# A change to a kernel

A Trainium2 kernel in raw Bass for eight cores. Each change is traced through the code before it is run; then its result is given, and at the end why.

## The inputs

From the reference program:

~~~python
D_MODEL = 1024
BATCH = 1
SEQ = 1024
DEPTH = 1
N_MEM = 256
MLSTM_HEADS = 4
MLSTM_HEAD_DIM = D_MODEL // 8
SB_HEADS = 4
SB_HEAD_DIM = D_MODEL // 16
MEM_HEADS = 4
MEM_HEAD_DIM = D_MODEL // 16
D_MLSTM = MLSTM_HEADS * MLSTM_HEAD_DIM
D_SB = SB_HEADS * SB_HEAD_DIM
D_MEMX = MEM_HEADS * MEM_HEAD_DIM
D_MIX = D_MLSTM + D_SB + D_MEMX
CONV_WIDTH = 4
CHUNK = 128
Q_BLOCK = 128
EPS = 1e-6
SPLIT_SIZES = (D_MLSTM,) * 5 + (MLSTM_HEADS, MLSTM_HEADS) + (D_SB,) * 4 + (D_MEMX,) * 2
D_IN = sum(SPLIT_SIZES)
kernel_name = "hybrid_mlstm_stickbreak_memxattn_layer"
_drawn_inputs = setup_inputs
def setup_inputs(seed: int = 0) -> dict:
    key = jax.random.key(seed)
    ks = jax.random.split(key, 16)
    f32 = jnp.float32
    nrm = lambda k, s: jax.random.normal(k, s, f32)
    return {
        "x": nrm(ks[0], (BATCH, SEQ, D_MODEL)),
        "mem": nrm(ks[1], (BATCH, N_MEM, D_MODEL)),
        "g_pre": 1.0 + 0.05 * nrm(ks[2], (D_MODEL,)),
        "w_in": nrm(ks[3], (D_MODEL, D_IN)) * D_MODEL ** -0.5,
        "conv_w": nrm(ks[4], (CONV_WIDTH, 2 * D_MLSTM)) * CONV_WIDTH ** -0.5,
        "conv_b": 0.01 * nrm(ks[5], (2 * D_MLSTM,)),
        "i_bias": 0.1 * nrm(ks[6], (MLSTM_HEADS,)),
        "f_bias": jnp.linspace(3.0, 6.0, MLSTM_HEADS, dtype=f32) + 0.1 * nrm(ks[7], (MLSTM_HEADS,)),
        "g_mlstm_head": 1.0 + 0.05 * nrm(ks[8], (D_MLSTM,)),
        "g_sb_head": 1.0 + 0.05 * nrm(ks[9], (D_SB,)),
        "g_mem_head": 1.0 + 0.05 * nrm(ks[10], (D_MEMX,)),
        "g_mem": 1.0 + 0.05 * nrm(ks[11], (D_MODEL,)),
        "w_mem_kv": nrm(ks[12], (D_MODEL, 2 * D_MEMX)) * D_MODEL ** -0.5,
        "w_out": nrm(ks[13], (D_MIX, D_MODEL)) * D_MIX ** -0.5,
        "g_post": 1.0 + 0.05 * nrm(ks[14], (D_MODEL,)),
    }
def setup_inputs(seed=0):
    import zlib
    import numpy as np
    out = dict(_drawn_inputs(seed))
    spreads = {}
    factors = {'conv_b': 21.575,
     'i_bias': 200.0,
     'g_mlstm_head': 15.199,
     'g_sb_head': 4.649,
     'g_mem_head': 4.639,
     'g_mem': 3.259}
    for name, (base, spread) in spreads.items():
        noise = np.random.default_rng([zlib.crc32(name.encode()), seed]).standard_normal(out[name].shape)
        drawn = base * np.exp(spread * noise) if base else spread * noise
        out[name] = __import__('jax').numpy.asarray(drawn.astype(out[name].dtype))
    for name, factor in factors.items():
        out[name] = (out[name] * factor).astype(out[name].dtype)
    return out
~~~

## The kernel

This version passes the check below. Parts that the changes do not touch are left out, as marked.

~~~python
from contextlib import ExitStack
import concourse.bass as bass
from concourse import mybir
ALU = mybir.AluOpType
ACT = mybir.ActivationFunctionType
AX_X = mybir.AxisListType.X
F32 = mybir.dt.float32
F32R = mybir.dt.float32r
BF16 = mybir.dt.bfloat16
NCORES = 8
P = 128
S = 1024
D = 1024
KT = D // P
NT = S // P
OWN = NT - 1
PRIOR = S - P
HALF = 512
NM = 256
H = 4
DH = 128
DA = 64
# ... lines 23 to 28 left out
C_QM, C_KM, C_VM, C_OM, C_ZM, C_IF = 0, 512, 1024, 1536, 2048, 2560
C_QS, C_KS, C_VS, C_ZS, C_QC, C_ZC = 2568, 2824, 3080, 3336, 3592, 3848
PT_CW, PT_CB, PT_GPRE, PT_GMEM, PT_GHEAD, N_PT = 0, 32, 40, 48, 56, 64
# ... lines 32 to 38 stand in the diff
PANEL_COL = {"k_s": C_KS, "q_s": C_QS, "q_c": C_QC, "k_m0": C_KM, "k_m1": C_KM + PW, "q_m0": C_QM, "q_m1": C_QM + PW,
# ... lines 40 to 46 stand in the diff
            "o_m0", "z_m0", "o_m1", "z_m1", "out2", "out3", "out0", "out1"]
LOW_POOL = ["v_s", "k_m0", "q_c", "v_m0", "q_m0", "k_m1", "q_m1", "z_c", "z_s", "v_m1", "o_m0", "z_m0", "o_m1",
            "z_m1", "out2", "out0", "out1"]
LOW_DVE = ["mem_k", "mem_v", "q_s", "out3"]
PIECE = 2
BANK = {"k_s00": 0, "k_s01": 1, "k_s10": 2, "k_s11": 3, "mem_k0": 0, "mem_k1": 1, "mem_v0": 2, "mem_v1": 3}
BANK |= {f"v_s{t}": t % 4 for t in range(NT)}
BANK |= {"q_sc": 0, "k_m00": 2, "k_m01": 3, "k_m10": 0, "k_m11": 1, "q_m0": 2, "q_m1": 3}
# ... lines 55 to 63 stand in the diff
WARM_UP = 10
LOW = 2 * KT
# ... lines 66 to 72 stand in the diff
        def sem(name):
            return ctx.enter_context(nc.semaphore(name))
        at = {"next": -(-nc.sbuf_base // 64) * 64}
        size = {F32: 4, F32R: 4, BF16: 2}
        def region(nbytes):
            base = at["next"]
            at["next"] = base + -(-nbytes // 64) * 64
            assert at["next"] <= nc.sbuf_top, (at["next"], nc.sbuf_top)
            return {"at": base, "end": at["next"], "base": base}
        def place(reg, name, shape, dt=F32):
            n = size[dt]
            for d in shape[1:]:
                n *= d
            t = nc.alloc_sbuf_tensor_at(name, shape, dt, offset=reg["at"])
            reg["at"] += -(-n // 64) * 64
            assert reg["at"] <= reg["end"], name
            return t
        def again(reg, skip=0):
# ... lines 91 to 98 stand in the diff
        ht = place(r_ht, "ht", [P, 2, KT, S], F32R)
        x_raw = place(again(r_ht, KT * S * 4), "x_raw", [P, KT, S])
        w_hi_of, w_lo_of, w_raw_of = {}, {}, {}
        def panel_at(home, reg, name, width=PW):
            n = KT * width * 4
            w_hi_of[home] = place(again(reg), f"{name}_hi", [P, KT, width], F32R)
            w_lo_of[home] = place(again(reg, n), f"{name}_lo", [P, KT, width], F32R)
# ... lines 106 to 112 stand in the diff
            return "VS" if name == "v_s" else HOME[name]
        def w_part(name, i):
            home = home_of(name)
# ... lines 116 to 122 left out
                n = int(home[1])
                return x_raw[:, :, PW * n:PW * n + PW]
            return w_raw_of[home][:, :, :]
# ... lines 126 to 132 stand in the diff
        xr_45 = place(again(r_k), "xr_45", [P, 2, D])
        k_s = place(again(r_k, 2 * S * 4), "k_s", [P, 2, S])
        ks_low = place(again(r_k, 2 * S * 4), "ks_low", [P, 2, S], F32R)
        q = again(r_k)
        yt_sc = [place(q, f"yt_sc_{part}", [P, H, P], F32R) for part in ("hi", "lo")]
        yt_m = [[place(q, f"yt_m{p}_{part}", [P, 2, P], F32R) for part in ("hi", "lo")] for p in range(2)]
        v_m = [place(again(r_v[p]), f"v_m_{p}", [P, NT, 2, VW]) for p in range(2)]
        xr_67 = place(again(r_v[0]), "xr_67", [P, 2, D])
        mraw = place(again(r_v[1]), "mraw", [P, 2, D])
        v_s = place(again(r_v[1]), "v_s", [P, NT, H * DA])
        q = again(r_v[0])
        pc, pc_t = (place(q, name, [P, S]) for name in ("pc", "pc_t"))
        q = again(r_v[0])
        x_own, gpost = place(q, "x_own", [P, D]), place(q, "gpost", [P, D])
        rs_bc = place(again(r_bc), "rs_bc", [P, S])
        result = place(again(r_bc), "result", [P, D])
# ... lines 149 to 152 left out
        og = place(again(r_q), "og", [P, H * P])
# ... lines 154 to 157 left out
        kw = place(again(r_kv), "kw", [P, 2, H, P])
        conv_in = place(again(r_kv), "conv_in", [P, S])
# ... lines 160 to 164 left out
        q = again(r_n)
# ... lines 166 to 173 left out
        q_twice = place(again(r_os), "q_twice", [P, H, 2, DA])
        r_gate = dict(r_c, base=r_c["at"])
        gates = place(r_c, "gates", [P, D])
        r_gate["end"] = r_c["at"]
        q = again(r_gate)
        q_c = place(q, "q_c", [P, 2, P])
# ... lines 180 to 191 left out
        qs_lo = place(again(r_sq), "qs_lo", [P, H, P], F32R)
# ... lines 193 to 196 left out
        pt = place(r_c, "pt", [P, N_PT])
# ... lines 198 to 217 left out
        s_par, s_gate, s_end, s_result, s_mt, s_mem = (sem(n) for n in (
            "s_par", "s_gate", "s_end", "s_result", "s_mt", "s_mem"))
        s_ks = [sem(f"s_ks{i}") for i in range(KT // 2)]
        s_xt = [sem(f"s_xt{i}") for i in range(KT)]
        s_x = [sem(f"s_x{i}") for i in range(3)]
        s_raw = {home: sem(f"s_raw_{home}") for home in ("S0", "S1", "S2", "T", "K", "H0", "H1", "H2")}
        ident_ready, consts_ready, warm_ready = sem("ident_ready"), sem("consts_ready"), sem("warm_ready")
        ks_hi, ks_lo, hi_done, lo_done, m_hi, m_lo = (sem(n) for n in (
            "ks_hi", "ks_lo", "hi_done", "lo_done", "m_hi", "m_lo"))
        sq_act, sq_dve, means_ready, factors_ready, bc_done, bc_ready = (sem(n) for n in (
            "sq_act", "sq_dve", "means_ready", "factors_ready", "bc_done", "bc_ready"))
# ... lines 229 to 234 left out
        pj_done = sem("pj_done")
# ... lines 236 to 244 left out
        cv_scaled, cv_first, cv_sum, cv_sig, cv_out = (sem(n) for n in (
            "cv_scaled", "cv_first", "cv_sum", "cv_sig", "cv_out"))
# ... lines 247 to 263 left out
        def release_of(name):
            return bank_free[BANK[name]], sum(BANK[n] == BANK[name] for n in GROUPS[:G[name] + 1])
        def conv_tile(kind, a):
            if kind == "k":
                return k_m[:, H - 1, :] if a in (1, 2) else conv_in[:, :], 0, k_m[:, a, :], H + a
            return q_in[:, a % 2, :], HALO, q_m[:, a, :], a
        def conv_no(kind, a):
            return CONV.index((kind, a)) + 1
        def head_part(t, h):
            return t[DA * (h % 2):DA * (h % 2) + DA]
        def keep_of(h):
            return sb_room[(0, 2, 0, 2)[h]]
        def share_of(h):
# ... lines 277 to 280 left out
        def _(sp):
            x3 = x.rearrange("(t p) d -> p t d", p=P)
            mem3 = mem.rearrange("(t p) d -> p t d", p=P)
            fetched = []
            def panel(name, after=()):
                assert name == PANELS[len(fetched)], name
                before = [n for n in fetched if HOME[n] == HOME[name]]
                fetched.append(name)
                if before and before[-1] in LAST_USE:
                    sp.wait_ge(pj_done, G[LAST_USE[before[-1]]] + 1)
                src = (w_mem[("mem_k", "mem_v").index(name)] if name in ("mem_k", "mem_v") else w_vs if name == "v_s"
                       else w_out[int(name[3])] if name[:3] == "out" else w_in[IN_PANELS.index(name)])
                sp.dma_start(w_raw(name), src).then_inc(s_raw[HOME[name]], 16)
            for n in range(KT // 2):
# ... lines 295 to 302 stand in the diff
                sp.dma_start(x_raw[:, ks, HALF:S], x_t[1][:, ks, :]).then_inc(s_xt[KT // 2 + n], 16)
# ... lines 304 to 319 stand in the diff
                sp.dma_start(head_part(k_stack, h + 1)[:, h, :].bitcast(F32),
                             head_part(ks_low, h)[:, h // 2, :].bitcast(F32)).then_inc(ks_moved[h], 16)
            panel("v_m0")
            panel("q_m0")
            panel("k_m1")
            panel("q_m1")
            sp.wait_ge(z_done, H)
            panel("z_c")
            sp.wait_ge(av_done, H)
# ... lines 329 to 334 left out
            sp.wait_ge(kv_done, len(ROUNDS))
            sp.wait_ge(n_done, 1)
            sp.dma_start(x_own[:, :], x[PRIOR:S, :]).then_inc(s_end, 16)
            sp.dma_start(gpost[:, :], bass.AP(g_post.tensor, 0, [[0, P], [1, D]])).then_inc(s_end, 16)
            panel("out2")
            panel("out3")
            sp.wait_ge(pj_done, G["v_m1_1"] + 1)
            panel("out0")
            sp.wait_ge(pj_done, G["v_m1_3"] + 1)
            panel("out1")
            for half in range(2):
                sp.wait_ge(res_ready, half + 1)
                cs = slice(HALF * half, HALF * half + HALF)
                sp.dma_start(out[:, cs], result[:, cs]).then_inc(s_result, 16)
            sp.wait_ge(s_result, 32)
        @block.gpsimd
        def _(pool):
# ... lines 352 to 373 left out
            def low(name):
                assert name == LOW_POOL[len(lowered)], name
                lowered.append(name)
                pool.wait_ge(w_hi, HI_ORDER.index(name) + 1)
# ... lines 378 to 382 left out
            low("v_s")
            low("k_m0")
            pool.wait_ge(bc_ready, 1)
            pool.wait_ge(ks_copied, 4)
            for m in range(2):
                for n in range(2):
                    ks = slice(HALF * n, HALF * n + HALF)
                    ins = pool.tensor_tensor(k_s[:, m, ks], k_s[:, m, ks], rs_bc[:, ks], ALU.mult)
                ins.then_inc(ks_scaled, 1)
            low("q_c")
# ... lines 393 to 398 left out
            low("v_m0")
            low("q_m0")
            low("k_m1")
            low("q_m1")
            low("z_c")
# ... lines 404 to 413 left out
        def _(pe):
            htp, mtp = (ht[:, 0], ht[:, 1]), (mt[:, 0], mt[:, 1])
            def wait_high(name):
                pe.wait_ge(w_hi, HI_ORDER.index(name) + 1)
            def wait_low(name):
                if name in LOW_DVE:
                    pe.wait_ge(w_lo_dve, LOW_DVE.index(name) + 1)
                else:
                    pe.wait_ge(w_lo, LOW_POOL.index(name) + 1)
            def open_group(name):
                before = [n for n in GROUPS[:G[name]] if BANK[n] == BANK[name]]
                if before:
                    pe.wait_ge(*release_of(before[-1]))
                return BANK[name]
            def product(dst, stat, move, passes, panel, first=0, end=3 * KT):
                for n in range(first, end):
                    i, j, k = passes[n]
                    if n == 0 and panel != "k_s":
                        wait_high(panel)
                    if n == LOW and panel != "k_s":
# ... lines 434 to 436 left out
            def features(name, panel, a, tok, first=0, end=3 * KT, src=htp):
                if first == 0:
                    open_group(name)
                last = product(bank(BANK[name], tok.stop - tok.start),
                               lambda i, k: w_part(panel, i)[:, k, P * a:P * a + P],
                               lambda j, k: src[j][:, k, tok], WEIGHTS_STAY, panel, first, end)
                if end == 3 * KT:
                    last.then_inc(pj_done, 1)
                return last
            def tokens(name, panels, t, src=htp):
                open_group(name)
                for a, panel in enumerate(panels):
                    n = VSW if panel == "v_s" else PW
                    last = product(bank(BANK[name], n, PW * a), lambda i, k: src[i][:, k, P * t:P * t + P],
                                   lambda j, k: w_part(panel, j)[:, k, 0:n], WEIGHTS_MOVE, panel)
                last.then_inc(pj_done, 1)
            def token_part(name, panel, t, part):
                if part == 0:
                    open_group(name)
                last = product(bank(BANK[name], PW), lambda i, k: htp[i][:, k, P * t:P * t + P],
                               lambda j, k: w_part(panel, j)[:, k, :], WEIGHTS_MOVE, panel, KT * part, KT * part + KT)
                if part == 2:
                    last.then_inc(pj_done, 1)
            pe.wait_ge(ident_ready, 1)
            for _ in range(WARM_UP):
                last = pe.matmul(bank(7, P), ident[:, :], ident[:, :], start=True, stop=True)
            last.then_inc(warm_ready, 1)
            for half in range(2):
                tok = slice(HALF * half, HALF * half + HALF)
                for n in range(KT // 2):
                    if half == 0:
                        pe.wait_ge(ks_hi, n + 1)
                    for k in (2 * n, 2 * n + 1):
                        pe.wait_ge(lo_done, KT * half + k + 1)
                        for a in range(2):
                            features(f"k_s{half}{a}", "k_s", a, tok, 2 * k, 2 * k + 2)
                    if n:
                        if half == 0:
                            pe.wait_ge(ks_lo, n)
                        for a in range(2):
                            features(f"k_s{half}{a}", "k_s", a, tok, LOW + 2 * n - 2, LOW + 2 * n)
                if half == 0:
                    pe.wait_ge(ks_lo, KT // 2)
                for a in range(2):
                    features(f"k_s{half}{a}", "k_s", a, tok, LOW + KT - 2)
            pe.wait_ge(m_lo, KT)
            for n in range(2):
                features(f"mem_k{n}", "mem_k", n, slice(0, NM), src=mtp)
            for t in range(2):
# ... lines 486 to 492 stand in the diff
                                         ident[:, :], start=True, stop=True)
                    last.then_inc(bc_done, 1)
            tokens("q_sc", ("q_s", "q_c"), OWN)
# ... lines 496 to 504 left out
            def key_part(a, half, part):
                features(f"k_m{a}{half}", f"k_m{a // 2}", a % 2, slice(HALF * half, HALF * half + HALF), KT * part,
                         KT * part + KT)
# ... lines 508 to 552 left out
            def sb_values(h):
# ... lines 554 to 556 left out
                for t in range(NT):
                    last = pe.matmul(bank(7, DA, DA * h), share_of(h)[:, P * t:P * t + P],
                                     v_s[:, t, DA * h:DA * h + DA], start=(t == 0), stop=(t == NT - 1))
                last.then_inc(av_done, 1)
            def own_queries(m):
                b, panel, a = open_group(f"q_m{m}"), f"q_m{m // 2}", m % 2
                tok = slice(PRIOR - HALO, S)
# ... lines 564 to 571 left out
                last.then_inc(pj_done, 1)
            def mem_scores():
# ... lines 574 to 576 left out
                for h in range(H):
                    last = pe.matmul(bank(4 + h % 2, NM, NM * (h // 2)), head_part(q_c, h)[:, h // 2, :],
# ... lines 579 to 590 left out
            def mem_values():
# ... lines 592 to 594 left out
                    for m in range(2):
                        last = pe.matmul(bank(7, DA, DA * (H + h)), pc_t[:, P * (2 * h + m):P * (2 * h + m) + P],
                                         v_c[:, m, DA * h:DA * h + DA], start=(m == 0), stop=(m == 1))
                last.then_inc(mem_sums_done, 1)
            def own_scores(p):
                for a in (2 * p, 2 * p + 1):
                    pe.wait_ge(cv_out, max(conv_no("k", a), conv_no("q", a)))
                if p == 0:
                    pe.wait_ge(t_copied, 2 * H)
                else:
                    pe.wait_ge(yt_high, 2)
                    pe.wait_ge(yt_low, 2)
                for n, h in enumerate((2 * p, 2 * p + 1)):
                    last = pe.matmul(bank(6, P, P * n), k_m[:, h, PRIOR:S], q_m[:, h, :], start=True, stop=True)
# ... lines 609 to 621 left out
            def turn_keys(p, r):
                n = len(ROUNDS) * p + r
                if n:
                    pe.wait_ge(kw_ready, n)
                else:
                    pe.wait_ge(k_ready, H)
                    pe.wait_ge(b_ready, H)
                for a in (2 * p, 2 * p + 1):
                    pe.wait_ge(cv_out, conv_no("k", a))
                for j, t in enumerate(ROUNDS[r]):
                    for i in range(2):
                        last = pe.transpose(bank(4, P, P * (2 * j + i)), k_m[:, 2 * p + i, P * t:P * t + P],
                                            ident[:, :])
                last.then_inc(kt_done, 1)
            def add_state(p, r):
# ... lines 637 to 641 left out
                for j, t in enumerate(ROUNDS[r]):
# ... lines 643 to 670 left out
            key_part(0, 0, 0)
            gate_sums()
            key_part(0, 0, 1)
            queries_turned()
            maxima_turned()
            key_part(0, 0, 2)
# ... lines 677 to 684 stand in the diff
            mem_turn(1)
            key_part(1, 0, 0)
            mem_values()
            sb_turn(0, 0)
            key_part(1, 0, 1)
            sb_turn(0, 1)
            key_part(1, 0, 2)
# ... lines 692 to 694 left out
            key_part(1, 1, 0)
            sb_turn(1, 1)
            key_part(1, 1, 1)
            sb_values(1)
            sb_scores(3)
            key_part(1, 1, 2)
# ... lines 701 to 705 left out
            def values(p, t):
                for part in range(3):
                    token_part(f"v_m{p}_{t}", f"v_m{p}", t, part)
            sb_turn(3, 0)
            values(0, OWN)
            sb_turn(3, 1)
            values(0, 0)
            sb_values(3)
            for t in range(1, OWN):
                values(0, t)
            own_queries(2)
            own_queries(3)
            key_part(2, 0, 0)
            turn_keys(0, 0)
            key_part(2, 0, 1)
            turn_keys(0, 1)
            add_state(0, 0)
            key_part(2, 0, 2)
            turn_keys(0, 2)
            add_state(0, 1)
            key_part(2, 1, 0)
# ... lines 727 to 729 left out
            key_part(2, 1, 1)
            own_values(0)
            add_state(0, 3)
            key_part(2, 1, 2)
            tokens("z_sc", ("z_s", "z_c"), OWN)
            inter(0)
            for half in range(2):
                for part in range(3):
# ... lines 738 to 746 stand in the diff
            add_state(1, 0)
            values(1, 4)
# ... lines 749 to 751 left out
            values(1, 5)
# ... lines 753 to 755 left out
            values(1, 6)
# ... lines 757 to 759 left out
            tokens_of = lambda a, panel, first, end: product(
                bank(BANK["oz1"], PW, PW * a), lambda i, k: htp[i][:, k, PRIOR:S],
# ... lines 762 to 765 left out
            tokens_of(1, "z_m1", 0, 3 * KT).then_inc(pj_done, 1)
            def y_part(k, i):
                return yt_sc[i][:, k - H, :] if k >= H else yt_m[k // 2][i][:, k % 2, :]
            def output_b(ks, first, last_of_all):
                for k in ks:
                    for n, (i, j) in enumerate(PASSES):
                        for a, panel in enumerate(("out2", "out3")):
                            ins = pe.matmul(bank(BANK["out_b"], PW, PW * a), y_part(k, i), w_part(panel, j)[:, k, :],
# ... lines 774 to 777 left out
            def output_a(ks, first, last_of_all):
                for k in ks:
                    for n, (i, j) in enumerate(PASSES):
                        ins = pe.matmul(bank(BANK["out_a"]), y_part(k, i), htp[j][:, k, 0:HALF],
# ... lines 782 to 797 left out
            output_b([2, 3], False, True).then_inc(pj_done, 1)
            output_a([2, 3], False, True).then_inc(pj_done, 1)
        @block.scalar
        def _(act):
# ... lines 802 to 807 stand in the diff
                assert name == HI_ORDER[len(raised)], name
                raised.append(name)
                act.wait_ge(s_raw[HOME[name]], 16 * sum(HOME[n] == HOME[name] and n != "k_s"
                                                        for n in PANELS[:PANELS.index(name) + 1]))
                func(w_part(name, 0), w_raw(name), ACT.Copy).then_inc(w_hi, 1)
            def x_high(half, n):
                tok = slice(HALF * half, HALF * half + HALF)
                act.wait_ge(s_xt[KT // 2 * half + n], 16)
                for k in (2 * n, 2 * n + 1):
                    func(ht[:, 0, k, tok], x_raw[:, k, tok], ACT.Copy, scale=pt[:, PT_GPRE + k:PT_GPRE + k + 1]
                         ).then_inc(hi_done, 1)
            def copy_group(name, dst, n, copied, count):
                act.wait_ge(pj_done, G[name] + 1)
                func(dst, bank(BANK[name], n), ACT.Copy).then_inc(copied, 1)
                act.wait_ge(copied, count)
                act.sem_inc(bank_free[BANK[name]], 1)
            def squares(src, t):
                chain(func(ps[:, 4 * HALF:6 * HALF], src, ACT.Square, accum_out=ssx[:, t:t + 1]))
                act.sem_inc(sq_act, 1)
            act.wait_ge(s_par, 16)
            for n in range(KT // 2):
                act.wait_ge(s_ks[n], 16)
                ks = slice(2 * n, 2 * n + 2)
                func(w_part("k_s", 0)[:, ks, :], w_raw("k_s")[:, ks, :], ACT.Copy).then_inc(ks_hi, 1)
# ... lines 832 to 834 left out
            high("mem_k")
            act.wait_ge(s_mt, 16)
            for k in range(KT):
                func(mt[:, 0, k, :], m_raw[:, k, :], ACT.Copy, scale=pt[:, PT_GMEM + k:PT_GMEM + k + 1]
                     ).then_inc(m_hi, 1)
            for a in range(2):
                copy_group(f"k_s0{a}", k_s[:, a, 0:HALF], HALF, ks_copied, a + 1)
# ... lines 842 to 861 stand in the diff
            high("k_m0")
            high("q_s")
# ... lines 864 to 866 left out
            high("q_c")
            for h in range(H):
                act.wait_ge(ks_scaled, h // 2 + 1)
                func(head_part(k_stack, h)[:, h, :], head_part(k_s, h)[:, h // 2, :], ACT.Copy).then_inc(ks_high, 1)
# ... lines 871 to 874 left out
            act.wait_ge(pj_done, G["q_sc"] + 1)
            b = BANK["q_sc"]
# ... lines 877 to 883 left out
            func(q_c[:, :, :].rearrange("p m t -> p (m t)"), bank(4, PW), ACT.Copy).then_inc(q_ready, 1)
            high("v_m0")
# ... lines 886 to 898 left out
            def conv_first(kind, a):
                src, first, dst, c = conv_tile(kind, a)
                act.wait_ge(cv_scaled, conv_no(kind, a))
                func(dst, src[:, first:], ACT.Identity, bias=pt[:, PT_CB + c:PT_CB + c + 1],
                     scale=pt[:, PT_CW + 3 * KT + c:PT_CW + 3 * KT + c + 1]).then_inc(cv_first, 1)
            def conv_sigmoid(kind, a):
                src, first, dst, c = conv_tile(kind, a)
                act.wait_ge(cv_sum, conv_no(kind, a))
                func(src[:, first:], dst, ACT.Sigmoid).then_inc(cv_sig, 1)
            z = ps[:, 4 * HALF:6 * HALF]
            def sb_keep(h):
                act.wait_ge(z_done, h + 1)
                if h >= 2:
# ... lines 912 to 917 left out
            def copy_values(p, n, t):
                name = f"v_m{p}_{t}"
                act.wait_ge(pj_done, G[name] + 1)
                func(v_m[p][:, t, :, 0:DH], bank(BANK[name], PW).rearrange("p (h e) -> p h e", h=2), ACT.Copy,
                     scale=rsx[:, t:t + 1]).then_inc(v_ready[p], 1)
                act.wait_ge(v_ready[p], n + 1)
                act.sem_inc(bank_free[BANK[name]], 1)
# ... lines 925 to 932 left out
            def turned_high(n, dst, width, first):
                act.wait_ge(yt_done, n)
                for m in range(width // P):
                    c = func(dst[0][:, m, :], bank(6, P, P * m), ACT.Copy,
                             scale=pt[:, PT_GHEAD + first + m:PT_GHEAD + first + m + 1])
# ... lines 938 to 943 left out
            high("q_m0")
            sb_beta(1)
            sb_keep(2)
            conv_first("k", 0)
            sb_beta(2)
            sb_keep(3)
            sb_beta(3)
# ... lines 951 to 973 stand in the diff
            conv_sigmoid("q", 2)
            conv_sigmoid("q", 3)
            high("o_m0")
            conv_first("k", 2)
            act.wait_ge(pj_done, G["z_sc"] + 1)
            func(gates[:, HALF:D], bank(BANK["z_sc"]), ACT.Sigmoid, scale=own_rs).then_inc(zsc_sig, 1)
            conv_sigmoid("k", 2)
            norm_factors(1, slice(0, 2 * H + 2))
            act.preload_act_table_set("sigmoid_and_others")
            high("z_m0")
            high("o_m1")
            conv_first("k", 3)
            copy_values(1, 0, V_ORDER[0])
            turned_high(1, yt_sc, HALF, H)
            copy_values(1, 1, V_ORDER[1])
            conv_sigmoid("k", 3)
            for n, t in enumerate(V_ORDER[2:4]):
                copy_values(1, n + 2, t)
            high("z_m1")
            def gate_sigmoid(p):
                act.wait_ge(pj_done, G[f"oz{p}"] + 1)
                if p:
                    act.wait_ge(z_gated, 1)
                func(og[:, :], bank(BANK[f"oz{p}"]), ACT.Sigmoid, scale=own_rs).then_inc(oz_sig, 1)
            gate_sigmoid(0)
            copy_values(1, 4, V_ORDER[4])
            high("out2")
            copy_values(1, 5, V_ORDER[5])
            high("out3")
            turned_high(2, yt_m[0], PW, 0)
            copy_values(1, 6, V_ORDER[6])
            high("out0")
            copy_values(1, 7, V_ORDER[7])
            high("out1")
# ... lines 1008 to 1010 left out
            act.wait_ge(pj_done, G["out_b"] + 1)
            func(bank(4), bank(BANK["out_b"]), ACT.Square, accum_out=sso[:, 0:1]).then_inc(out_squared, 1)
            act.wait_ge(pj_done, G["out_a"] + 1)
            func(bank(5), bank(BANK["out_a"]), ACT.Square, accum_out=sso[:, 1:2]).then_inc(out_squared, 1)
            act.wait_ge(out_squared, 2)
            act.wait_ge(means_ready, 4)
            chain(func(rso[:, :], sso[:, 1:2], ACT.Ln, scale=1.0 / D, bias=sso[:, 0:1]))
            func(rso[:, :], rso[:, :], ACT.Exp, scale=-0.5).then_inc(norms_ready, 1)
        @block.vector
        def _(dve):
            chain = Chain(dve, self_dve)
            def squares(src, t):
                chain(dve.scalar_tensor_tensor(out=ps[:, 6 * HALF:8 * HALF], in0=src, scalar=1.0, in1=src, op0=ALU.mult,
                                               op1=ALU.mult, accum_out=ssx[:, t:t + 1]))
                dve.sem_inc(sq_dve, 1)
            def x_low(half, n):
                tok = slice(HALF * half, HALF * half + HALF)
                for k in (2 * n, 2 * n + 1):
                    dve.wait_ge(hi_done, KT * half + k + 1)
                    dve.scalar_tensor_tensor(out=ht[:, 1, k, tok], in0=x_raw[:, k, tok],
                                             scalar=pt[:, PT_GPRE + k:PT_GPRE + k + 1],
# ... lines 1032 to 1034 left out
            def low(name):
                assert name == LOW_DVE[len(lowered)], name
                lowered.append(name)
                dve.wait_ge(w_hi, HI_ORDER.index(name) + 1)
                dve.tensor_tensor(w_part(name, 1), w_raw(name), w_part(name, 0).bitcast(F32), ALU.subtract
                                  ).then_inc(w_lo_dve, 1)
            dve.wait_ge(s_par, 16)
            for n in range(KT // 2):
# ... lines 1043 to 1045 left out
                dve.tensor_tensor(w_part("k_s", 1)[:, ks, :], w_raw("k_s")[:, ks, :],
                                  w_part("k_s", 0)[:, ks, :].bitcast(F32), ALU.subtract).then_inc(ks_lo, 1)
            for n in range(KT // 2):
                x_low(1, n)
            low("mem_k")
            for k in range(KT):
                dve.wait_ge(m_hi, k + 1)
                dve.scalar_tensor_tensor(out=mt[:, 1, k, :], in0=m_raw[:, k, :],
                                         scalar=pt[:, PT_GMEM + k:PT_GMEM + k + 1], in1=mt[:, 0, k, :].bitcast(F32),
                                         op0=ALU.mult, op1=ALU.subtract).then_inc(m_lo, 1)
# ... lines 1056 to 1071 stand in the diff
            def low_part_of_keys(h):
                dve.wait_ge(ks_high, h + 1)
                dve.tensor_tensor(head_part(ks_low, h)[:, h // 2, :], head_part(k_s, h)[:, h // 2, :],
                                  head_part(k_stack, h)[:, h, :].bitcast(F32), ALU.subtract).then_inc(ks_lowed, 1)
            for t in range(NT):
                dve.wait_ge(pj_done, G[f"v_s{t}"] + 1)
                b = BANK[f"v_s{t}"]
# ... lines 1079 to 1085 stand in the diff
                    low_part_of_keys(2 * (t - 5) + 1)
            def per_head(t):
                return t.unsqueeze(2).broadcast_to([P, NT, H])
# ... lines 1089 to 1135 left out
            def conv_scale(kind, a):
                src = conv_tile(kind, a)[0]
                if kind == "q":
                    b = BANK[f"q_m{a}"]
                    dve.wait_ge(pj_done, G[f"q_m{a}"] + 1)
                    chain(dve.tensor_copy(q_lo[:, :], bank(b, NQ, NQ)))
                    chain(dve.tensor_tensor(src, bank(b, NQ), q_lo[:, :], ALU.add))
                    dve.sem_inc(bank_free[b], 1)
                    dve.tensor_tensor(src, src, rs_bc[:, PRIOR - HALO:S], ALU.mult).then_inc(cv_scaled, 1)
                else:
                    b = BANK[f"k_m{a}0"]
                    dve.wait_ge(pj_done, G[f"k_m{a}1"] + 1)
                    dve.tensor_tensor(src, ps[:, b * HALF:b * HALF + S], rs_bc[:, :], ALU.mult).then_inc(cv_scaled, 1)
                    dve.wait_ge(cv_scaled, conv_no(kind, a))
                    dve.sem_inc(bank_free[b], 1)
                    dve.sem_inc(bank_free[b + 1], 1)
            def conv_taps(kind, a):
                src, first, dst, c = conv_tile(kind, a)
                width = S if kind == "k" else NQ
                dve.wait_ge(cv_first, conv_no(kind, a))
                for j in (2, 1, 0):
                    back = CW - 1 - j
                    o = dst[:, back:] if kind == "k" else dst
                    w = pt[:, PT_CW + j * KT + c:PT_CW + j * KT + c + 1]
                    ins = dve.scalar_tensor_tensor(out=o, in0=src[:, max(first - back, 0):width - back], scalar=w,
                                                   in1=o, op0=ALU.mult, op1=ALU.add)
                    if j:
                        chain(ins)
                ins.then_inc(cv_sum, 1)
            def conv_gate(kind, a):
                src, first, dst, c = conv_tile(kind, a)
                dve.wait_ge(cv_sig, conv_no(kind, a))
                dve.scalar_tensor_tensor(out=dst, in0=dst, scalar=DH ** -0.5 if kind == "k" else 1.0,
                                         in1=src[:, first:], op0=ALU.mult, op1=ALU.mult).then_inc(cv_out, 1)
            def sb_scan(h):
                keep = keep_of(h)
                dve.wait_ge(k_ready, h + 1)
                chain(dve.tensor_tensor_scan(keep[:, S - 1::-1], keep[:, S - 1::-1], keep[:, S - 1::-1], 1.0, ALU.mult,
                                             ALU.bypass))
            def sb_share(h):
                dve.wait_ge(b_ready, h + 1)
                dve.tensor_tensor(beta[:, 0:S - 1], beta[:, 0:S - 1], keep_of(h)[:, 1:S], ALU.mult
                                  ).then_inc(a_ready, 1)
            def sb_turned(h, part):
                dve.wait_ge(t_done, 2 * h + part + 1)
                if part == 0:
                    dve.wait_ge(a_ready, h + 1)
                dve.tensor_copy(share_of(h)[:, HALF * part:HALF * part + HALF], bank(6)).then_inc(t_copied, 1)
# ... lines 1184 to 1186 left out
            sb_turned(0, 0)
            dve.wait_ge(mem_sums_done, 1)
            sb_turned(0, 1)
            sb_share(1)
            conv_scale("k", 0)
            sb_turned(1, 0)
            sb_scan(2)
            sb_turned(1, 1)
            sb_share(2)
            conv_taps("k", 0)
            sb_turned(2, 0)
# ... lines 1198 to 1218 stand in the diff
            chain(dve.tensor_reduce(ss8[:, :], ob, AX_X, ALU.add))
            chain(dve.tensor_tensor(ss8[:, :], ss8[:, :], r8[:, :], ALU.mult))
            chain(dve.tensor_tensor(ss8[:, :], ss8[:, :], r8[:, :], ALU.mult))
            chain(dve.tensor_scalar(ss8[:, :], ss8[:, :], 1.0 / DA, EPS, ALU.mult, ALU.add))
            dve.wait_ge(cv_out, conv_no("q", 1))
            def weighted_keys(p, r):
                n = len(ROUNDS) * p + r
                dve.wait_ge(kt_done, n + 1)
                if n >= 2:
                    dve.wait_ge(kv_done, n - 1)
# ... lines 1229 to 1273 left out
            def gate_pair(p):
                b = BANK[f"oz{p}"]
# ... lines 1276 to 1290 left out
            def turned_low(n, dst, width, first):
                dve.wait_ge(yt_high, n)
                for m in range(width // P):
                    ins = dve.scalar_tensor_tensor(out=dst[1][:, m, :], in0=bank(6, P, P * m),
                                                   scalar=pt[:, PT_GHEAD + first + m:PT_GHEAD + first + m + 1],
# ... lines 1296 to 1300 left out
            conv_scale("q", 2)
            conv_scale("q", 3)
# ... lines 1303 to 1305 left out
            conv_taps("q", 2)
            first_values(0)
            conv_taps("q", 3)
            conv_gate("q", 2)
            conv_gate("q", 3)
            state_copy(0)
            conv_scale("k", 2)
            conv_taps("k", 2)
            own_rs = rsx[:, OWN:OWN + 1]
            dve.wait_ge(zsc_sig, 1)
            chain(dve.scalar_tensor_tensor(out=gates[:, HALF:D], in0=bank(BANK["z_sc"]), scalar=own_rs,
                                           in1=gates[:, HALF:D], op0=ALU.mult, op1=ALU.mult))
            dve.sem_inc(bank_free[BANK["z_sc"]], 1)
            pair_sums(0)
            conv_gate("k", 2)
# ... lines 1321 to 1324 left out
            dve.tensor_tensor(gates[:, HALF:D], gates[:, HALF:D], os_[:, :, :].rearrange("p h e -> p (h e)"), ALU.mult
                              ).then_inc(y_sc, 1)
            conv_scale("k", 3)
            conv_taps("k", 3)
            dve.memset(v_m[1][:, :, :, DH:VW], 1.0).then_inc(ones_set, 1)
            conv_gate("k", 3)
# ... lines 1331 to 1350 left out
            dve.tensor_scalar(sso[:, 0:1], sso[:, 0:1], 1.0 / D, EPS, ALU.mult, ALU.add).then_inc(means_ready, 1)
            for n, (name, first) in enumerate((("out_b", HALF), ("out_a", 0))):
                dve.wait_ge(out_squared, n + 1)
                chain(dve.tensor_tensor(result[:, first:first + HALF], bank(BANK[name]), gpost[:, first:first + HALF],
# ... lines 1355 to 1360 left out
def kernel(**inputs):
# ... lines 1362 to 1369 left out
    def columns(a):
        return a.reshape(-1, P).T
# ... lines 1372 to 1376 left out
    shared = {
        "in_mem": mem,
        "in_mem_t": whole(mem.T.reshape(KT, P, NM).transpose(1, 0, 2)),
# ... lines 1380 to 1404 left out
~~~

## The check

Each version is built for the chip and then run in the instruction-level simulator with its race detector on. The run must end, and the outputs must be finite and agree with the reference within bounds. A version can fail by a data race, a semaphore race, a deadlock, NaN or inf, wrong values, a read of memory that it has not written, or a refusal by the build. The simulator fills memory that was never written with NaN and refuses most reads of bytes that still belong to an earlier tile.

## Change 1, to the kernel above

~~~diff
--- before.py
+++ after.py
@@ -32,7 +32,7 @@
 PW = 256
 GW = 2 * H
 VSW = PW + GW
-HOME = {"k_s": "S0", "mem_k": "S1", "mem_v": "S2", "v_s": "S0", "k_m0": "S1", "q_s": "S2", "q_c": "T", "v_m0": "S0",
+HOME = {"k_s": "S0", "mem_k": "S1", "mem_v": "S2", "v_s": "T", "k_m0": "S1", "q_s": "S2", "q_c": "S0", "v_m0": "S0",
         "q_m0": "S2", "k_m1": "S1", "q_m1": "S2", "z_c": "K", "z_s": "T", "v_m1": "S0", "o_m0": "S2", "z_m0": "K",
         "o_m1": "T", "z_m1": "S1", "out2": "S2", "out3": "K", "out0": "H0", "out1": "H1"}
 PANELS = list(HOME)
@@ -40,7 +40,7 @@
              "z_s": C_ZS, "z_c": C_ZC, "v_m0": C_VM, "v_m1": C_VM + PW, "o_m0": C_OM, "o_m1": C_OM + PW,
              "z_m0": C_ZM, "z_m1": C_ZM + PW}
 IN_PANELS = list(PANEL_COL)
-LAST_USE = {"k_s": "k_s11", "mem_k": "mem_k1", "mem_v": "mem_v1", "v_s": "v_s7", "k_m0": "k_m11", "q_s": "q_sc",
+LAST_USE = {"k_s": "k_s11", "mem_k": "mem_k1", "mem_v": "mem_v1", "v_s": "v_s7", "k_m0": "k_m11", "q_s": "q_sc", "q_c": "q_sc",
             "q_m0": "q_m1", "v_m0": "v_m0_6", "k_m1": "k_m31", "q_m1": "q_m3", "z_s": "z_sc", "z_c": "z_sc",
             "o_m0": "oz0", "z_m0": "oz0"}
 HI_ORDER = ["mem_k", "mem_v", "v_s", "k_m0", "q_s", "q_c", "v_m0", "q_m0", "k_m1", "q_m1", "z_c", "z_s", "v_m1",
@@ -55,9 +55,9 @@
 V_ORDER = [OWN] + list(range(OWN))
 BANK |= {f"v_m0_{t}": n % 4 for n, t in enumerate(V_ORDER)}
 BANK |= {"q_m2": 0, "q_m3": 1, "k_m20": 2, "k_m21": 3, "z_sc": 0, "k_m30": 2, "k_m31": 3}
-BANK |= {f"v_m1_{t}": (1, 0, 2, 3)[n] for n, t in enumerate(V_ORDER[:4])}
+BANK |= {f"v_m1_{t}": (1, 0)[n] for n, t in enumerate(V_ORDER[:2])}
 BANK |= {"oz0": 1}
-BANK |= {f"v_m1_{t}": (0, 2, 3)[n % 3] for n, t in enumerate(V_ORDER[4:])}
+BANK |= {f"v_m1_{t}": (2, 3, 0)[n % 3] for n, t in enumerate(V_ORDER[2:])}
 BANK |= {"oz1": 1, "out_b": 3, "out_a": 2}
 GROUPS = list(BANK)
 G = {name: n for n, name in enumerate(GROUPS)}
@@ -66,7 +66,7 @@
 WEIGHTS_STAY = [(0, i, k) for k in range(KT) for i in range(2)] + [(1, 0, k) for k in range(KT)]
 WEIGHTS_MOVE = [(i, 0, k) for k in range(KT) for i in range(2)] + [(0, 1, k) for k in range(KT)]
 PASSES = ((0, 0), (1, 0), (0, 1))
-CONV = [("k", 0), ("k", 1), ("q", 0), ("q", 1), ("q", 2), ("q", 3), ("k", 2), ("k", 3)]
+CONV = [("k", 0), ("q", 0), ("q", 1), ("k", 1), ("q", 2), ("q", 3), ("k", 2), ("k", 3)]
 ROUNDS = [(0, 1), (2, 3), (4, 5), (6,)]
 def hybrid_block(nc, x, x_t, gate_in, mem, mem_t, params, w_in, w_vs, w_mem, w_out, g_post, out):
     with ExitStack() as ctx:
@@ -91,8 +91,8 @@
             return {"at": reg["base"] + skip, "end": reg["end"]}
         PANEL = KT * PW * 4
         r_ht = region(2 * KT * S * 4)
-        r_slots = [region(2 * KT * VSW * 4), region(2 * PANEL), region(2 * PANEL)]
-        r_kst, r_t, r_k = region(2 * PANEL), region(2 * PANEL), region(H * S * 4)
+        r_slots = [region(2 * PANEL) for _ in range(3)]
+        r_kst, r_t, r_k = region(2 * PANEL), region(2 * KT * VSW * 4), region(H * S * 4)
         r_v = [region(NT * 2 * VW * 4) for _ in range(2)]
         r_bc = region(S * 4)
         r_c = {"at": at["next"], "end": nc.sbuf_top}
@@ -106,7 +106,7 @@
             w_raw_of[home] = place(again(reg, n), f"{name}_raw", [P, KT, width])
         for i in range(3):
             panel_at(f"S{i}", r_slots[i], f"w{i}")
-        panel_at("VS", r_slots[0], "wvs", VSW)
+        panel_at("VS", r_t, "wvs", VSW)
         panel_at("T", r_t, "wt")
         panel_at("K", r_kst, "wk")
         def home_of(name):
@@ -126,7 +126,7 @@
         mt = place(again(r_kst), "mt", [P, 2, KT, NM], F32R)
         m_raw = place(again(r_kst, KT * NM * 4), "m_raw", [P, KT, NM])
         k_stack = place(again(r_kst), "k_stack", [P, H, S], F32R)
-        xr_03 = place(again(r_t), "xr_03", [P, 4, D])
+        xr_03 = place(again(r_slots[0]), "xr_03", [P, 4, D])
         q = again(r_t)
         sb_room = [place(q, f"sb_room{i}", [P, S]) for i in range(3)]
         k_m = place(again(r_k), "k_m", [P, H, S])
@@ -295,8 +295,6 @@
                 ks = slice(2 * n, 2 * n + 2)
                 sp.dma_start(w_raw("k_s")[:, ks, :], w_in[IN_PANELS.index("k_s")][:, ks, :]).then_inc(s_ks[n], 16)
                 sp.dma_start(x_raw[:, ks, 0:HALF], x_t[0][:, ks, :]).then_inc(s_xt[n], 16)
-                if n == 0:
-                    sp.dma_start(pt[:, :], params).then_inc(s_par, 16)
             fetched.append("k_s")
             for n in range(KT // 2):
                 ks = slice(2 * n, 2 * n + 2)
@@ -304,16 +302,17 @@
             panel("mem_k")
             sp.dma_start(m_raw[:, :, :], mem_t).then_inc(s_mt, 16)
             panel("mem_v")
-            sp.dma_start(xr_03[:, :, :], x3[:, 0:4, :]).then_inc(s_x[0], 16)
             panel("v_s")
-            sp.dma_start(xr_45[:, :, :], x3[:, 4:6, :]).then_inc(s_x[1], 16)
-            sp.dma_start(xr_67[:, :, :], x3[:, 6:8, :]).then_inc(s_x[2], 16)
+            sp.dma_start(xr_45[:, :, :], x3[:, 4:6, :]).then_inc(s_x[0], 16)
+            sp.dma_start(xr_67[:, :, :], x3[:, 6:8, :]).then_inc(s_x[1], 16)
             sp.dma_start(mraw[:, :, :], mem3).then_inc(s_mem, 16)
+            sp.wait_ge(pj_done, G["k_s11"] + 1)
+            sp.dma_start(xr_03[:, :, :], x3[:, 0:4, :]).then_inc(s_x[2], 16)
             sp.dma_start(gate_par[:, :], gate_in).then_inc(s_gate, 16)
             panel("k_m0")
             panel("q_s")
-            sp.wait_ge(sq_act, 2)
-            sp.wait_ge(sq_dve, 2)
+            sp.wait_ge(sq_act, 5)
+            sp.wait_ge(sq_dve, 5)
             panel("q_c")
             for h in range(H):
                 sp.wait_ge(ks_lowed, h + 1)
@@ -486,7 +485,7 @@
                 tokens(f"mem_v{t}", ("mem_v",), t, mtp)
             for t in range(NT):
                 tokens(f"v_s{t}", ("v_s",), t)
-                if t == 2:
+                if t == 5:
                     pe.wait_ge(factors_ready, 1)
                     for m in range(NT + 2):
                         last = pe.matmul(bank(4 + m // 4, P, P * (m % 4)), rsx[:, m:m + 1].broadcast_to([P, P]),
@@ -677,8 +676,8 @@
             mem_scores()
             maxima_spread()
             key_part(0, 1, 0)
+            key_part(0, 1, 1)
             sb_scores(0)
-            key_part(0, 1, 1)
             mem_turn(0)
             key_part(0, 1, 2)
             sb_scores(1)
@@ -738,9 +737,10 @@
                     key_part(3, half, part)
             values(1, OWN)
             turn_sc()
-            for t in range(3):
-                values(1, t)
+            values(1, 0)
             tokens("oz0", ("o_m0", "z_m0"), OWN)
+            values(1, 1)
+            values(1, 2)
             turn_keys(1, 0)
             values(1, 3)
             turn_keys(1, 1)
@@ -802,6 +802,7 @@
             chain = Chain(act, self_act)
             def func(dst, src, f, **kwargs):
                 return act.activation(dst, src, f, **kwargs)
+            act.dma_start(pt[:, :], params).then_inc(s_par, 16)
             act.preload_act_table_set("natural_log_exp_and_others")
             raised = []
             def high(name):
@@ -842,20 +843,20 @@
             high("mem_v")
             for a in range(2):
                 copy_group(f"k_s1{a}", k_s[:, a, HALF:S], HALF, ks_copied, a + 3)
+            high("v_s")
             act.wait_ge(s_x[0], 16)
-            squares(xr_03[:, 0, :], 0)
-            squares(xr_03[:, 2, :], 2)
+            squares(xr_45[:, 0, :], 4)
             for n in range(2):
                 copy_group(f"mem_k{n}", k_c[:, n, :], NM, kc_copied, n + 1)
-            high("v_s")
             act.wait_ge(s_x[1], 16)
-            squares(xr_45[:, 0, :], 4)
-            act.wait_ge(s_x[2], 16)
             squares(xr_67[:, 0, :], 6)
             act.wait_ge(s_mem, 16)
             squares(mraw[:, 0, :], NT)
             for n in range(2):
                 copy_group(f"mem_v{n}", v_c[:, n, :], NM, kc_copied, n + 3)
+            act.wait_ge(s_x[2], 16)
+            squares(xr_03[:, 0, :], 0)
+            squares(xr_03[:, 2, :], 2)
             act.wait_ge(means_ready, 1)
             chain(func(rsx[:, :], rsx[:, :], ACT.Ln))
             func(rsx[:, :], rsx[:, :], ACT.Exp, scale=-0.5).then_inc(factors_ready, 1)
@@ -951,23 +952,23 @@
             conv_sigmoid("k", 0)
             conv_first("k", 1)
             act.wait_ge(mem_sums_done, 1)
-            for n, t in enumerate(V_ORDER[:2]):
-                copy_values(0, n, t)
+            copy_values(0, 0, V_ORDER[0])
+            conv_first("q", 0)
+            conv_first("q", 1)
+            high("k_m1")
+            copy_values(0, 1, V_ORDER[1])
+            conv_sigmoid("q", 0)
+            conv_sigmoid("q", 1)
             conv_sigmoid("k", 1)
-            high("k_m1")
             for n, t in enumerate(V_ORDER[2:4]):
                 copy_values(0, n + 2, t)
             high("q_m1")
-            high("z_c")
             for n, t in enumerate(V_ORDER[4:6]):
                 copy_values(0, n + 4, t)
-            conv_first("q", 0)
-            conv_first("q", 1)
-            copy_values(0, 6, V_ORDER[6])
+            high("z_c")
             high("z_s")
-            copy_values(0, 7, V_ORDER[7])
-            conv_sigmoid("q", 0)
-            conv_sigmoid("q", 1)
+            for n, t in enumerate(V_ORDER[6:]):
+                copy_values(0, n + 6, t)
             high("v_m1")
             conv_first("q", 2)
             conv_first("q", 3)
@@ -1056,16 +1057,16 @@
             low("mem_v")
             dve.wait_ge(ident_ready, 1)
             dve.tensor_copy(sel[:, :, :], ident[0:H, 0:H].unsqueeze(2).broadcast_to([H, H, P]))
+            dve.wait_ge(warm_ready, 1)
             dve.wait_ge(s_x[0], 16)
-            dve.wait_ge(warm_ready, 1)
-            squares(xr_03[:, 1, :], 1)
-            squares(xr_03[:, 3, :], 3)
+            squares(xr_45[:, 1, :], 5)
             dve.wait_ge(s_x[1], 16)
-            squares(xr_45[:, 1, :], 5)
-            dve.wait_ge(s_x[2], 16)
             squares(xr_67[:, 1, :], 7)
             dve.wait_ge(s_mem, 16)
             squares(mraw[:, 1, :], NT + 1)
+            dve.wait_ge(s_x[2], 16)
+            squares(xr_03[:, 1, :], 1)
+            squares(xr_03[:, 3, :], 3)
             dve.wait_ge(sq_act, 5)
             dve.tensor_scalar(rsx[:, :], ssx[:, :], 1.0 / D, EPS, ALU.mult, ALU.add).then_inc(means_ready, 1)
             dve.wait_ge(factors_ready, 1)
@@ -1079,7 +1080,7 @@
                 dve.tensor_scalar(gt[:, t, :], bank(b, GW, PW), rsx[:, t:t + 1], None, ALU.mult)
                 chain(dve.tensor_scalar(v_s[:, t, :], bank(b, PW), rsx[:, t:t + 1], None, ALU.mult))
                 dve.sem_inc(bank_free[b], 1)
-                if t == 2:
+                if t == 4:
                     low("q_s")
                 if t in (5, 6):
                     low_part_of_keys(2 * (t - 5))
@@ -1198,21 +1199,21 @@
             sb_scan(3)
             sb_turned(2, 1)
             sb_share(3)
-            conv_scale("k", 1)
             conv_gate("k", 0)
-            sb_turned(3, 0)
             conv_scale("q", 0)
             conv_scale("q", 1)
+            sb_turned(3, 0)
+            conv_scale("k", 1)
             sb_turned(3, 1)
+            conv_taps("q", 0)
+            conv_taps("q", 1)
             conv_taps("k", 1)
             dve.wait_ge(av_done, H)
             dve.tensor_copy(os_[:, :, :].rearrange("p h e -> p (h e)"), bank(7)).then_inc(os_ready, 1)
             dve.memset(v_m[0][:, :, :, DH:VW], 1.0).then_inc(ones_set, 1)
-            conv_gate("k", 1)
-            conv_taps("q", 0)
-            conv_taps("q", 1)
             conv_gate("q", 0)
             conv_gate("q", 1)
+            conv_gate("k", 1)
             chain(dve.reciprocal(r8[:, H:2 * H], sums[:, :]))
             ob = sq[:, :].rearrange("p (h e) -> p h e", h=2 * H)
             chain(dve.tensor_tensor(ob, os_[:, :, :], os_[:, :, :], ALU.mult))
~~~

### Trace

1. Hunks in order.
- HOME: `v_s` goes to T, `q_c` to S0. LAST_USE gains `q_c: q_sc`.
- BANK: `v_m1` groups after the first two cycle through banks 2, 3, 0, on either side of `oz0`.
- CONV: now k0, q0, q1, k1, q2, q3, k2, k3.
- Regions: `r_slots[0]` shrinks, `r_t` grows. `wvs` moves to `r_t`, `xr_03` to `r_slots[0]`.
- SP: `pt` load removed; x tiles arrive as 45, 67, 03 on `s_x[0..2]`; `q_c` waits for five squares on each engine.
- PE: factor broadcast at t == 5; `key_part(0,1,1)` before `sb_scores(0)`; `oz0` earlier.
- ACT: `pt` DMA, squares order, order of conv, high and copy calls.
- DVE: squares order, `low("q_s")` at t == 4, order of conv scale, taps and gate.

2. Space. `PANEL` is 8*256*4 = 8192 bytes, so a slot is 16384; `VSW` is 264, so `r_t` is 2*8*264*4 = 16896. The two sizes merely swap and the total stays. `xr_03` needs 4*1024*4 = 16384 and exactly fills S0. The three `sb_room` tiles need 12288 of 16896. Both fit.

3. Can `xr_03` overwrite live `k_s` weights? SP now executes `sp.wait_ge(pj_done, G["k_s11"] + 1)`, value 4, before that DMA. PE consumed `ks_hi` and `ks_lo` before those products, so the ACT and DVE accesses are covered too. `q_c` then overwrites `xr_03` only after `sq_act >= 5` and `sq_dve >= 5`, which are all the squares. `v_m0` finds `before[-1] == "q_c"` and waits for `q_sc`. S0 closes.

4. Panel counts. `high("v_s")` counts one T panel, 16; `high("q_c")` counts S0 without `k_s`, 16; `v_m0` then wants 32 and `z_s` wants 32 on T. Each matches the increments by `s_raw[HOME[name]]`. `v_s` fills `r_t` with no earlier tenant printed. `z_done` from sb scores follows the `v_s` products on PE, and matmuls complete in program order (the Trainium skill, TensorE page), so `sb_keep` writes `sb_room` after the panel is consumed.

5. Parameters. `act.dma_start(pt[:, :], params).then_inc(s_par, 16)` is an HWDGE copy, legal from ACT. ACT and DVE both still wait `s_par, 16`. `xr_45`, `xr_67` and `mraw` lose the implied wait on `k_s11`, but sit at the front of `r_k` and in the two `r_v` regions; `k_s` begins 8192 bytes into `r_k`. No printed early access meets them.

6. Does moving the broadcast to t == 5 form a cycle? PE `v_s4` and `v_s5` need banks 0 and 1, released by DVE trips 0 and 1. DVE enters that loop after `factors_ready`, which depends on squares and `means_ready`, not on `bc_done`. At t == 4 DVE waits for `high("q_s")`, whose raw data needs only `mem_v1`. ACT reaches that high after `factors_ready` through `high("k_m0")`. At t == 5 `low_part_of_keys` waits on `ks_high`, downstream of `bc_done`, which PE issues after `v_s5` without needing `v_s6`. The lines that set `bc_ready` are left out, but the printed dependencies show no cycle.

7. Late banks. GROUPS runs v_m1_7:1, v_m1_0:0, oz0:1, v_m1_1:2, v_m1_2:3, v_m1_3:0, v_m1_4:2, v_m1_5:3, v_m1_6:0, matching PE's `values(1, OWN)`, `values(1, 0)`, `oz0`, `values(1, 1)`, `values(1, 2)`. `open_group` derives each release count from this list. The `out0` and `out1` fetches still wait for `v_m1_1` and `v_m1_3`, so the token columns they replace were used.

8. Conv numbering. `conv_no` is k0=1, q0=2, q1=3, k1=4, q2=5, q3=6, k2=7, k3=8. Every stage must increment its semaphore in that order.
- `cv_scaled` on DVE: k0, q0, q1, k1. Matches.
- `cv_sum` on DVE: k0, q0, q1, k1. Matches.
- `cv_sig` on ACT: k0, q0, q1, k1. Matches.
- `cv_out` on DVE: k0, q0, q1, k1. Matches.
- `cv_first` on ACT: `conv_first("k", 0)` gives 1. The unchanged lines `conv_sigmoid("k", 0)` and `conv_first("k", 1)` stand before `act.wait_ge(mem_sums_done, 1)`. Only after that and `copy_values(0, 0, V_ORDER[0])` come `conv_first("q", 0)` and `conv_first("q", 1)`. The real order is k0, k1, q0, q1. It does not match.

9. Could ACT deadlock at the early `conv_first("k", 1)`? It waits `cv_scaled >= 4`. DVE supplies 2 and 3 from `conv_scale("q", 0)` and `("q", 1)`, then passes `sb_turned(3, 0)` and issues `conv_scale("k", 1)` for 4. `sb_turn(3, 0)` precedes `values(0, OWN)` on PE, and its operands come from `sb_share(3)`, already passed on DVE, and `sb_beta(3)`, already issued on ACT. The own-query groups `q_m0` and `q_m1` precede `v_m0_7` in GROUPS. Part of PE's list is left out, but no cycle appears; ACT proceeds.

10. What does DVE do with the misnumbered count? `conv_taps("q", 0)` executes `dve.wait_ge(cv_first, conv_no(kind, a))`, that is 2. `conv_first("k", 1)` raises the count to 2. DVE then runs `scalar_tensor_tensor` with `out=o` and `in1=o`, where `o` is `q_m[:, 0, :]`. ACT's `activation` writes that same tile in `conv_first("q", 0)`, which would raise the count to 3.

11. Does something else order the two? Before the taps DVE passes `sb_turned(3, 1)`, which waits `t_done >= 8` from PE. PE got there through `sb_turn(3, 0)`, `values(0, OWN)` and `sb_turn(3, 1)`. None of these depends on ACT's later `conv_first("q", 0)`: ACT itself waits for `v_m0_7` in `copy_values(0, 0, ...)` first, and `values(0, OWN)` waits for no ACT copy of its own result. No edge leads from the ACT write to the DVE read and write.

12. The shift repeats: `conv_taps("q", 1)` waits 3, met by `conv_first("q", 0)`, while `q_m[:, 1, :]` is written at 4. `conv_taps("k", 1)` waits 4 and is safe. From q2 on, the count is at least 4 and aligned again.

13. Classification. The increments all come from ACT in a fixed order, so the count itself is deterministic; the missing thing is an order between an ACT write and DVE accesses of `q_m`. If DVE wins, it also reads a tile before its first value arrives and ACT then overwrites the taps, giving unwritten data or wrong values as followers. The missing edge exists on every schedule, so a race detector is likely to report it. Layout, panel, bank and broadcast changes close. The forecast is a data race on `q_m[:, 0, :]` between ACT's `conv_first("q", 0)` and DVE's `conv_taps("q", 0)`.

Verdict before the run: it fails with a data race (chance of passing: 3 in 100).

### Result

The version failed with a data race.

~~~text
RaceCondition: Single-core race (core 0)
READ(q_m_97) without proper synchronization with prior op WRITE(q_m_97) which is Activation instruction #89, but this READ is only synchronized with Activation instructions through #87.
Prior Instruction I-2348 : ACT Activation wait:S[cv_scaled]>=2 out=[dt.float32@q_m_97_set:[[512, 128], [1, 128]]] in=[dt.float32@q_in_111_set+4:[[264, 128], [1, 128]], dt.float32@pt_132_set+32:[[64, 128], [1, 1]], dt.float32@pt_132_set+24:[[64, 128], [1, 1]], 0] func=ActivationFunctionType.Identity  update:S[cv_first]++1
Current Instruction I-2760 : DVE TensorScalarPtr wait:S[cv_first]>=2 out=[dt.float32@q_m_97_set:[[512, 128], [1, 128]]] in=[dt.float32@q_in_111_set+3:[[264, 128], [1, 128]], dt.float32@pt_132_set+16:[[64, 128], [1, 1]], dt.float32@q_m_97_set:[[512, 128], [1, 128]]] op0=AluOpType.mult reverse0=False op1=AluOpType.add reverse1=False apply_transpose=False is_tensor_scalar_addr=False is_scalar_tensor_tensor=True is_tensor_tensor_scan=False negate_second_output=False  update:S[self_dve]++1
~~~

## Trying a fix

Steps 8 and 10 found it. Activation #89 is `conv_first("q", 0)` writing `q_m`; its own wait is `cv_scaled` >= 2. The read is a tap of `conv_taps("q", 0)`, whose `cv_first` >= 2 reaches only #87. ACT must issue k1 after q1, matching `CONV`.

~~~diff
--- before.py
+++ after.py
@@ -951,9 +951,9 @@
             sb_beta(3)
             conv_sigmoid("k", 0)
-            conv_first("k", 1)
             act.wait_ge(mem_sums_done, 1)
             copy_values(0, 0, V_ORDER[0])
             conv_first("q", 0)
             conv_first("q", 1)
+            conv_first("k", 1)
             high("k_m1")
             copy_values(0, 1, V_ORDER[1])
~~~

`cv_first` now counts k0, q0, q1, k1, so the taps' waits for 2, 3 and 4 each cover their own tile. DVE issues `conv_scale("k", 1)` before those taps, and that also frees bank 0 for `v_m0_7`, so ACT's copy closes no cycle. The other printed orders match `CONV`. What remains is a second fault in the moved regions, or one resting on left-out lines that the race hid. Chance of passing: 87 in 100.

The patched version passed the check.

The pass confirms that issuing `conv_first("k", 1)` after both q tiles cures the fault; the patched version was not run on a chip. It gives up k1's place on ACT before `act.wait_ge(mem_sums_done, 1)`. The unchanged `dve.wait_ge(cv_out, conv_no("q", 1))` now waits for 3 instead of 4 and no longer counts k1's gate. The check found no fault there, but the line deserves a look.

## Why change 1 failed

Where each tile's own write makes its own increment, as in these conv stages, a wait on the count protects a tile only if that increment must be among those that it counts, and `conv_no` assumes one issue order for that; the rule comes from the message and the code. A wait high enough to include the write is safe in any order, as the wait for 4 in `conv_taps("k", 1)` was. Before the change `CONV` ran k0, k1, q0, q1, which was ACT's issue order. A chip would be exposed too: ACT and DVE synchronize only through semaphores, and if DVE ran first, ACT's later write would erase the taps. How often that timing occurs is not run.

The trace in hindsight. The forecast of the failure was right, by the right cause. Step 8 decided it by comparing issue order with `conv_no` for each semaphore; steps 10 and 11 found the pair and the missing edge. Step 7 holds, also for the fetches: `out0` lands in columns 0 to 255 of `x_raw`, whose last readers are `v_m1_0` and `v_m1_1`, and `out1` lands in columns 256 to 511, last read by `v_m1_2` and `v_m1_3`. Step 1 is wrong in one detail: the `v_m1` groups that cycle through banks 2, 3, 0 all come after `oz0`, and the first two come before it, as the list in step 7 shows. Steps 4, 6, 9 and 11 lean partly on left-out lines; the patched version's pass brought no fault there to light.

To carry over. When a list that supplies semaphore wait values is reordered, compare it with the issue order of every stage that increments each semaphore, including issue lines that the diff leaves unchanged.
